# A change to a kernel

A Trainium2 kernel in raw Bass. Each change is traced through the code before it is run; then its result is given, and at the end why.

## The inputs

From the reference program:

~~~python
D_MODEL = 1024
BATCH = 1
SEQ = 256
DEPTH = 2
N_BRANCH = 3
W_BRANCH = 1024
SC_KERNEL = 3
CV_KERNEL = 31
CHUNK = 128
SG_HEADS = 8
SG_HEAD_DIM = W_BRANCH // SG_HEADS
IN_COLS = 7 * W_BRANCH
N_EXPERTS = 16
N_GROUPS = 4
EXPERTS_PER_GROUP = N_EXPERTS // N_GROUPS
TOP_K = 2
D_EXPERT = 512
MOE_BLOCK = 128
ALPHA = (2.0 * DEPTH) ** 0.25
BETA = (8.0 * DEPTH) ** -0.25
LN_EPS = 1e-5
kernel_name = 'hybrid_conv_sgu_moe_deepnorm'
_drawn_inputs = setup_inputs
def setup_inputs(seed: int = 0) -> dict:
    key = jax.random.key(seed)
    ks = jax.random.split(key, 32)
    f32 = jnp.float32
    def nrm(k, shape, s):
        return jax.random.normal(k, shape, f32) * s
    d, wb, e, fe = D_MODEL, W_BRANCH, N_EXPERTS, D_EXPERT
    return {
        'x': nrm(ks[0], (BATCH, SEQ, d), 1.0),
        'c': nrm(ks[1], (BATCH, d), 1.0),
        'w_ada': nrm(ks[2], (DEPTH, d, 6 * d), d ** -0.5),
        'b_ada': nrm(ks[3], (DEPTH, 6 * d), 0.02),
        'w_in': nrm(ks[4], (DEPTH, d, IN_COLS), d ** -0.5),
        'sc_conv': nrm(ks[5], (DEPTH, SC_KERNEL, wb), SC_KERNEL ** -0.5),
        'cv_conv': nrm(ks[6], (DEPTH, CV_KERNEL, wb), CV_KERNEL ** -0.5),
        'cv_conv_b': nrm(ks[7], (DEPTH, wb), 0.02),
        'cv_ln_g': 1.0 + nrm(ks[8], (DEPTH, wb), 0.05),
        'cv_ln_b': nrm(ks[9], (DEPTH, wb), 0.02),
        'sg_ln_g': 1.0 + nrm(ks[10], (DEPTH, wb), 0.05),
        'sg_ln_b': nrm(ks[11], (DEPTH, wb), 0.02),
        'sg_w': nrm(ks[12], (DEPTH, SG_HEADS, CHUNK, CHUNK), CHUNK ** -0.5),
        'sg_b': 1.0 + nrm(ks[13], (DEPTH, SG_HEADS, CHUNK), 0.1),
        'w_branch': nrm(ks[14], (DEPTH, N_BRANCH, wb, d), BETA * wb ** -0.5),
        'w_gate': nrm(ks[15], (DEPTH, d, N_BRANCH, d), d ** -0.5),
        'b_gate': nrm(ks[16], (DEPTH, N_BRANCH, d), 0.02),
        'w_o': nrm(ks[17], (DEPTH, d, d), BETA * d ** -0.5),
        'ln1_g': 1.0 + nrm(ks[18], (DEPTH, d), 0.05),
        'ln1_b': nrm(ks[19], (DEPTH, d), 0.02),
        'w_router': nrm(ks[20], (d, e), d ** -0.5),
        'b_router': nrm(ks[21], (e,), 0.01),
        'w1': nrm(ks[22], (DEPTH, e, d, fe), d ** -0.5),
        'w3': nrm(ks[23], (DEPTH, e, d, fe), d ** -0.5),
        'w2': nrm(ks[24], (DEPTH, e, fe, d), BETA * fe ** -0.5),
        'ln2_g': 1.0 + nrm(ks[25], (DEPTH, d), 0.05),
        'ln2_b': nrm(ks[26], (DEPTH, d), 0.02),
    }
def setup_inputs(seed=0):
    import zlib
    import numpy as np
    out = dict(_drawn_inputs(seed))
    spreads = {}
    factors = {'cv_conv_b': 8.0,
     'cv_ln_g': 8.0,
     'cv_ln_b': 28.603,
     'sg_ln_g': 8.0,
     'sg_ln_b': 42.584,
     'sg_b': 6.463,
     'b_gate': 8.0}
    for name, (base, spread) in spreads.items():
        noise = np.random.default_rng([zlib.crc32(name.encode()), seed]).standard_normal(out[name].shape)
        drawn = base * np.exp(spread * noise) if base else spread * noise
        out[name] = jnp.asarray(drawn.astype(out[name].dtype))
    for name, factor in factors.items():
        out[name] = (out[name] * factor).astype(out[name].dtype)
    return out
~~~

## The kernel

This version passes the check below. Parts that the changes do not touch are left out, as marked.

~~~python
from contextlib import ExitStack
# ... lines 2 to 7 stand in the diff
AX_X = mybir.AxisListType.X
P = 128
DEPTH = 2
D = 1024
T = 256
TT = T // P
KD = D // P
HALF = D // 2
MT = HALF // P
SC_TAPS, CV_TAPS = 3, 31
HEADS = 8
# ... lines 19 to 26 left out
LN_EPS = 1e-5
# ... lines 28 to 33 stand in the diff
SHIFT1, SCALE1, SHIFT2, SCALE2 = 0, 1, 2, 3
# ... lines 35 to 40 left out
ROW_SG, ROW_LN1, ROW_LN2, ROW_GATE = 0, 3, 5, 7
# ... lines 42 to 45 left out
N_CONST = C_IOTA + SLOTS
# ... lines 47 to 68 stand in the diff
    by_act = {8, 9, 12, 13, 2, 3, 10, 11}
    uses = [(("turn1", i), "act" if i % 2 == 0 else "dve") for i in range(KD // 2)]
    for what, n in PE_ORDER:
        if what == "mix":
            uses += [(("mix", i), "dve") for i in range(HEADS // 2)]
        elif what in ("mean", "ada"):
# ... lines 75 to 85 left out
USE = {what: i for i, (what, _) in enumerate(USES)}
# ... lines 87 to 104 stand in the diff
        mod = sb("mod", [P, 4, KD])
# ... lines 106 to 120 left out
        CV_PAD = CV_TAPS - 1
# ... lines 122 to 127 stand in the diff
            at[0] += n
            return shared[:, at[0] - n:at[0]]
        gate_a = part(full).rearrange("p (k t) -> p k t", k=KD)
# ... lines 131 to 149 stand in the diff
        onehot = part(TT * SLOTS).rearrange("p (n s) -> p n s", n=TT)
        iota = part(SLOTS)
# ... lines 152 to 166 left out
        c_ready = sem("c_ready")
        unit_in = [sem(f"unit_in{s}") for s in range(RING)]
        bank_full = sem("bank_full")
        drained = {"act": sem("act_drained"), "dve": sem("dve_drained")}
# ... lines 171 to 176 stand in the diff
        sgw_masked = sem("sgw_masked")
        sgv_ready = sem("sgv_ready")
# ... lines 179 to 186 stand in the diff
        moe_zeroed, pos_step = sem("moe_zeroed"), sem("pos_step")
        xe_ready, pick_ready = sem("xe_ready"), sem("pick_ready")
# ... lines 189 to 195 stand in the diff
        branch_v = w_branch.rearrange("l b (k p) n -> l b p k n", p=P)
# ... lines 197 to 200 left out
        def slot(s, k=KD):
            return ring[:, s, :].rearrange("p (k n) -> p k n", k=k)
        def unit_dram(u, l):
            what, n = UNITS[u]
            cols = lambda i: slice(i * HALF, (i + 1) * HALF)
            if what == "ada":
                if n < NEXT:
                    return ada_v[(l + 1) % DEPTH][:, :, cols(n)]
                return ada_v[l][:, :, cols(n)]
            if what == "in":
                return in_v[l][:, :, cols(n)]
            if what == "gate":
                return gate_v[l][:, :, n[0], cols(n[1])]
            if what == "branch":
                return branch_v[l, n[0]][:, :, cols(n[1])]
            return o_v[l][:, :, cols(n)]
# ... lines 217 to 223 stand in the diff
            what, n = UNITS[u]
            if what == "ada":
                ada_summed(eng, l, n)
            else:
                filled(eng, l, (what, n, 1))
        def filled(eng, l, what):
            eng.wait_ge(bank_full, l * N_USES + (NEXT + USE[what] + 1))
        def after_drain(eng, l, what):
            who, n = DRAINED[what]
            eng.wait_ge(drained[who], l * N_DRAINED[who] + (n + (NEXT if who == "dve" else 0)))
        def bank(what):
            return psum[USE[what] % BANKS]
        block = ctx.enter_context(nc.Block())
        @block.sync
        def _(sp):
# ... lines 239 to 247 left out
            for n in range(NEXT):
                sp.dma_start(slot(n), ada_v[0][:, :, n * HALF:(n + 1) * HALF]).then_inc(unit_in[n], 16)
            with sp.Fori(0, DEPTH) as l:
                for u in range(len(UNITS)):
# ... lines 252 to 270 stand in the diff
                    for q in range(2):
                        n = sp.value_load(blocks_i[0:1, bass.ds(2 * pair + (q - 2), 1)], min_val=1, max_val=T // BLOCK)
                        sp.reg_add(done, done, n)
                        expert(2 * pair + q, 3 * q, lambda _, last_read: sp.wait_ge(last_read, sp.snap(done)))
# ... lines 275 to 281 left out
        def _(pool):
            nc.gpsimd.memset(ones[:], 1.0).then_inc(consts_ready, 1)
            nc.gpsimd.memset(mean_w[:], 1.0 / D).then_inc(consts_ready, 1)
# ... lines 285 to 301 stand in the diff
                pool.dma_start(tri16, consts[:, C_TRI16:C_IOTA].rearrange("p (a b) -> p a b", a=EXPERTS)).then_inc(moe_consts_in, 16)
# ... lines 303 to 307 left out
        def _(act):
# ... lines 309 to 316 left out
            def turn(l, name, which, shift, scale):
                for i in range(0, KD // 2, 2):
                    filled(act, l, (name, i))
                    for j in range(2):
                        k = 2 * i + j
                        ins = nc.scalar.activation(u_ch[:, k, :], bank((name, i))[:, j * T:(j + 1) * T], ACT.Identity,
                                                   bias=mod[:, shift, k:k + 1], scale=mod[:, scale, k:k + 1])
                    ins.then_inc(drained["act"], 1)
            def pairs(l, unit, dst, func):
                for i in range(2):
                    filled(act, l, (*unit, i))
                    nc.scalar.activation(dst(i), bank((*unit, i))[:], func).then_inc(drained["act"], 1)
            def two(buf, col, i):
                k = MT * col + 2 * i
                return buf[:, k:k + 2, :].rearrange("p k t -> p (k t)")
            def gates(l, b, dst, col):
                for i in range(2):
                    filled(act, l, ("gate", (b, col), i))
                    for j in range(2):
                        k = MT * col + 2 * i + j
                        ins = nc.scalar.activation(dst[:, k, :], bank(("gate", (b, col), i))[:, j * T:(j + 1) * T],
                                                   ACT.Sigmoid, bias=chan_at(l, B_GATE + b, k))
                    ins.then_inc(drained["act"], 1)
            def chan_at(l, v, k):
                return chan_sb[:, bass.ds(l, 1), v, k:k + 1].rearrange("p a b -> p (a b)")
# ... lines 342 to 375 stand in the diff
                nc.scalar.activation(r_small[:, 1], r_small[:, 0], ACT.Exp).then_inc(exp_ready, 1)
                for k in range(0, KD, 2):
                    filled(act, l, ("gather", k))
                    nc.scalar.activation(sorted_ch[:, k, 0:SLOTS], bank(("gather", k))[:], ACT.Identity,
                                         bias=mod[:, SHIFT2, k:k + 1],
# ... lines 381 to 383 left out
                def expert(pair, q):
                    e = 2 * pair + q
                    n = act.value_load(blocks_i[0:1, bass.ds(e, 1)], min_val=1, max_val=T // BLOCK)
                    with act.Fori(0, n):
                        b = act.snap(n_blk)
                        act.wait_ge(h1_ready, b + 1)
                        nc.scalar.activation(silu_e, ps_h1[:, 0:T], ACT.Silu).then_inc(silu_ready, 1)
                        act.wait_ge(turn_ready, b + 1)
                        nc.scalar.activation(turned, ps_turn[:], ACT.Copy).then_inc(turned_ready, 1)
                        act.wait_ge(y_ready, b + 1)
                        for h in range(2):
                            ins = nc.scalar.activation(y_two[q * BLOCK:(q + 1) * BLOCK, h * HALF:(h + 1) * HALF],
                                                       ps_y[h * BLOCK:(h + 1) * BLOCK, :], ACT.Copy)
                        ins.then_inc(y_copied, 1)
                        act.reg_add(n_blk, n_blk, 1)
# ... lines 399 to 403 left out
        def _(dve):
# ... lines 405 to 414 left out
            def then(l, ins):
                steps[0] += 1
                ins.then_inc(chain, 1)
                dve.wait_ge(chain, l * DVE_CHAIN + steps[0])
            def drain(ins):
                ins.then_inc(drained["dve"], 1)
# ... lines 421 to 425 left out
            def ada_sums(l, n, w, before, link):
                acc = ada_sum[:, n % 2, :]
                before()
                link(v.tensor_scalar(acc, w[:, 0, :], c_act[:, 0:1], None, ALU.mult))
                for k in range(1, KD):
                    ins = v.scalar_tensor_tensor(out=acc, in0=w[:, k, :], scalar=c_act[:, k:k + 1], in1=acc,
                                                 op0=ALU.mult, op1=ALU.add)
                    if k < KD - 1:
                        link(ins)
                ins.then_inc(ada_ready, 1)
            def ada_unit(l, n):
# ... lines 437 to 443 stand in the diff
                if part in (2, 5):
# ... lines 445 to 451 left out
            def ada_out(l, n):
                filled(dve, l, ("ada", n))
                if ADA_PARTS[n] in (2, 5):
                    dve.wait_ge(gates_in, 16 * (l + 1))
                drain(ada_store((l + 1) % DEPTH if n < NEXT else l, n, bank(("ada", n))))
# ... lines 457 to 483 left out
            def conv3(l, pair):
# ... lines 485 to 490 left out
                for j in range(1, SC_TAPS):
# ... lines 492 to 497 left out
                    dve.wait_ge(chain, l * DVE_CHAIN + steps[0])
            def flat(buf, col, i):
                k = MT * col + 2 * i
# ... lines 501 to 507 stand in the diff
                ins.then_inc(ln_var, 1)
                dve.wait_ge(ln_std, 3 * l + n + 1)
                then(l, v.reciprocal(rstd[:], std[:]))
                dve.wait_ge(rows_in, row_in)
# ... lines 512 to 519 stand in the diff
                steps[0] += 1
                dve.wait_ge(chain, l * DVE_CHAIN + steps[0])
# ... lines 522 to 526 left out
            for n in range(NEXT):
                dve.wait_ge(unit_in[n], 16)
                ada_sums(0, n, slot(n), lambda: dve.wait_ge(bank_full, n - 1) if n >= 2 else None, link_first)
                if n:
                    dve.wait_ge(bank_full, n)
                    drain(ada_store(0, n - 1, psum[n - 1]))
            dve.wait_ge(bank_full, NEXT)
            drain(ada_store(0, NEXT - 1, psum[NEXT - 1]))
            dve.wait_ge(drained["dve"], NEXT)
# ... lines 536 to 542 stand in the diff
                        what = ("in", 6 + col, i)
                        filled(dve, l, what)
                        k = MT * col + 2 * i
                        drain(v.tensor_tensor(cv_in[:, k:k + 2, CV_PAD:CV_PAD + T], ps2(what), flat(glu_sig, col, i), ALU.mult))
                    after_drain(dve, l, ("in", 6 + col, 1))
                    conv31(l, 2 * col, col)
                after_drain(dve, l, ("in", 13, 1))
                for t in range(TT):
# ... lines 551 to 559 stand in the diff
# ... lines 560 to 562 left out
                        drain(v.tensor_tensor(sc_in[:, k:k + 2, SC_PAD:SC_PAD + T], ps2(what), flat(y_a, col, i), ALU.mult))
                    after_drain(dve, l, ("in", 4 + col, 1))
# ... lines 565 to 587 stand in the diff
                    filled(dve, l, what)
                    if i >= 2:
                        dve.wait_ge(yc_ready, (HEADS // 2) * l + i - 1)
                    srow = row_buf[:, 2, :].rearrange("p (h t) -> p h t", h=HEADS)
                    o4 = tmp[:, i % 2, :].rearrange("p (h n t) -> p h n t", h=2, n=TT)
                    drain(v.tensor_tensor(o4, bank(what)[:].rearrange("p (h n t) -> p h n t", h=2, n=TT),
                                          srow[:, 2 * i:2 * i + 2, :].unsqueeze(2).broadcast_to([P, 2, TT, P]), ALU.add))
# ... lines 595 to 610 stand in the diff
                        what = ("branch", (b, col), i)
                        filled(dve, l, what)
                        if first:
                            drain(v.tensor_tensor(flat(merged, col, i), ps2(what), flat(gate, col, i), ALU.mult))
                        else:
                            t2 = tmp[:, i, :].rearrange("p (k t) -> p k t", k=2)
                            drain(v.tensor_tensor(t2, ps2(what), flat(gate, col, i), ALU.mult))
                            after_drain(dve, l, what)
                            ins = v.tensor_tensor(flat(merged, col, i), flat(merged, col, i), t2, ALU.add)
                            if b == 1:
# ... lines 621 to 646 stand in the diff
# ... lines 647 to 762 left out
                for h in range(2):
# ... lines 764 to 770 stand in the diff
            mm = nc.tensor.matmul
# ... lines 772 to 777 left out
            def open_bank(l, what):
                i = USE[what]
                if i >= BANKS:
                    after_drain(pe, l, USES[i - BANKS][0])
                return psum[i % BANKS]
            def fill(what, ins):
                ins.then_inc(bank_full, 1)
            def ada(n, ps):
# ... lines 786 to 788 left out
                else:
# ... lines 790 to 816 stand in the diff
                    for j in range(2):
                        for t in range(TT):
                            ins = nc.tensor.transpose(ps[:, j * T + t * P:j * T + (t + 1) * P],
                                                      x_tok[:, t, (2 * i + j) * P:(2 * i + j + 1) * P], ident[:])
# ... lines 821 to 826 stand in the diff
                pe.wait_ge(ada_ready, n + 1)
                ada(n, psum[n])
            pe.wait_ge(drained["dve"], NEXT)
            with pe.Fori(0, DEPTH) as l:
                pe.wait_ge(ln2_done, l * TT + PRIMED)
                turn(l, "turn1")
                for what, n in PE_ORDER:
                    if what == "mix":
                        pe.wait_ge(sgv_ready, TT * (l + 1))
                        pe.wait_ge(sgw_masked, l + 1)
                        for i in range(HEADS // 2):
                            ps = open_bank(l, ("mix", i))
# ... lines 839 to 844 left out
                    elif what in ("mean", "var"):
                        ps = open_bank(l, (what, 0))
# ... lines 847 to 854 left out
                    elif what == "ada":
                        ps = open_bank(l, (what, n))
# ... lines 857 to 877 stand in the diff
# ... lines 878 to 882 left out
                ps = open_bank(l, ("ranks", 0))
# ... lines 884 to 890 left out
                for k in range(KD):
                    ps = open_bank(l, ("gather", k))
# ... lines 893 to 959 left out
    ada = b_ada.reshape(DEPTH, 6, D)
    chan = np.concatenate([cols(ada[:, [0, 1, 3, 4]]), cols(sc_conv), cols(cv_conv), cols(cv_conv_b),
                           cols(cv_ln_g), cols(cv_ln_b), cols(b_gate)], axis=2)
    rows = np.stack([sg_ln_g, sg_ln_b, sg_b.reshape(DEPTH, D), ln1_g, ln1_b, ln2_g, ln2_b, ada[:, 2], ada[:, 5]], axis=1)
# ... lines 964 to 985 left out
~~~

## The check

Each version is built for the chip and then run in the instruction-level simulator with its race detector on. The run must end, and the outputs must be finite and agree with the reference within bounds. A version can fail by a data race, a semaphore race, a deadlock, NaN or inf, wrong values, a read of memory that it has not written, or a refusal by the build. The simulator fills memory that was never written with NaN and refuses most reads of bytes that still belong to an earlier tile. The race detector takes semaphore waits and drains, with what follows from them, as order. Queue order serves between TensorE's matmuls and transposes, except in the row-tile case below; on another engine it does not order a compute instruction's write after an earlier compute instruction's read, whatever the distance. It also counts as data races, when nothing orders them, two engines on one PSUM bank and 32-partition quadrant, reads included; two matmuls from different row tiles of one tiling mode into one bank and quadrant; and two Pool instructions in which different Q7 cores both read or both write the same 16 partitions, the cores being counted from each operand's start partition. A wait on an engine's compute instruction covers its earlier compute instructions. Most reads of SBUF or PSUM bytes last written under another tensor's name are refused, padding included.

## Change 1, to the kernel above

~~~diff
--- before.py
+++ after.py
@@ -2,6 +2,7 @@
 import concourse.bass as bass
 from concourse import mybir
 F32 = mybir.dt.float32
+F32R = mybir.dt.float32r
 I32 = mybir.dt.int32
 ALU = mybir.AluOpType
 ACT = mybir.ActivationFunctionType
@@ -28,6 +29,9 @@
 PRIMED = 1
 BIG = 4096.0
 RING = 6
+RAW = 4
+CHUNKS = 4
+KC = KD // CHUNKS
 SLOT = KD * HALF
 BANKS = 8
 BANK = 512
@@ -47,22 +51,23 @@
 ADA_PARTS = [0, 0, 1, 1, 2, 2, 3, 3, 4, 4, 5, 5]
 NEXT = 4
 UNITS = [("in", 8), ("in", 6), ("in", 9), ("in", 7),
-         ("in", 12), ("in", 13), ("ada", 4), ("in", 2), ("ada", 5), ("in", 4),
-         ("in", 3), ("in", 5), ("in", 0), ("ada", 6), ("in", 1), ("ada", 7),
-         ("in", 10), ("ada", 8), ("in", 11), ("ada", 9),
-         ("gate", (0, 0)), ("ada", 10), ("gate", (0, 1)), ("ada", 11), ("gate", (2, 0)), ("gate", (2, 1)),
-         ("branch", (0, 0)), ("branch", (0, 1)), ("ada", 0), ("ada", 1), ("gate", (1, 0)), ("gate", (1, 1)),
-         ("branch", (2, 0)), ("branch", (2, 1)), ("ada", 2), ("ada", 3), ("branch", (1, 0)), ("branch", (1, 1)),
-         ("o", 0), ("o", 1)]
+         ("in", 12), ("in", 13), ("in", 2), ("in", 4), ("in", 3), ("ada", 4),
+         ("in", 5), ("ada", 5), ("in", 0), ("in", 1), ("in", 10), ("in", 11),
+         ("gate", (0, 0)), ("ada", 6), ("gate", (0, 1)), ("ada", 7), ("gate", (2, 0)), ("ada", 8), ("gate", (2, 1)),
+         ("branch", (0, 0)), ("ada", 9), ("branch", (0, 1)), ("ada", 10), ("gate", (1, 0)), ("ada", 11),
+         ("gate", (1, 1)), ("branch", (2, 0)), ("ada", 0), ("branch", (2, 1)), ("ada", 1), ("branch", (1, 0)),
+         ("ada", 2), ("branch", (1, 1)), ("ada", 3), ("o", 0), ("o", 1)]
+PRODUCTS = [u for u in UNITS if u[0] != "ada"]
 PE_ORDER = [("in", 8), ("in", 6), ("in", 9), ("in", 7), ("in", 12), ("in", 13), ("in", 2), ("in", 4), ("in", 3),
-            ("ada", 4), ("ada", 5), ("in", 5), ("in", 0), ("in", 1), ("in", 10), ("in", 11), ("mean", 0),
-            ("ada", 6), ("ada", 7), ("mix", 0), ("gate", (0, 0)), ("var", 0), ("gate", (0, 1)), ("ada", 8), ("ada", 9),
-            ("gate", (2, 0)), ("gate", (2, 1)), ("ada", 10), ("ada", 11), ("branch", (0, 0)), ("branch", (0, 1)),
-            ("gate", (1, 0)), ("ada", 0), ("ada", 1), ("gate", (1, 1)), ("branch", (2, 0)), ("branch", (2, 1)),
-            ("branch", (1, 0)), ("ada", 2), ("ada", 3), ("branch", (1, 1)), ("o", 0), ("o", 1)]
+            ("in", 5), ("in", 0), ("ada", 4), ("ada", 5), ("in", 1), ("in", 10), ("in", 11), ("mix", 0),
+            ("gate", (0, 0)), ("mean", 0), ("gate", (0, 1)), ("ada", 6), ("ada", 7), ("gate", (2, 0)), ("var", 0),
+            ("gate", (2, 1)), ("branch", (0, 0)), ("ada", 8), ("ada", 9), ("branch", (0, 1)),
+            ("gate", (1, 0)), ("gate", (1, 1)), ("ada", 10), ("ada", 11), ("branch", (2, 0)), ("ada", 0), ("ada", 1),
+            ("branch", (2, 1)), ("branch", (1, 0)), ("ada", 2), ("ada", 3), ("branch", (1, 1)), ("o", 0), ("o", 1)]
+assert PRODUCTS == [u for u in PE_ORDER if u in PRODUCTS]
 ADA_ORDER = [n for what, n in PE_ORDER if what == "ada"]
 UNIT = {u: i for i, u in enumerate(UNITS)}
-MIX = [len(range(s, len(UNITS), RING)) for s in range(RING)]
+MIX = [len(range(s, len(UNITS), RAW)) if s < RAW else 0 for s in range(RING)]
 MOE_PAIRS = EXPERTS // 2
 PER_SLOT = [m + MOE_PAIRS for m in MIX]
 def bank_uses():
@@ -87,18 +92,25 @@
 N_USES = len(USES)
 N_DRAINED = {e: sum(w == e for _, w in USES) for e in ("act", "dve")}
 DRAINED = {what: (e, sum(w == e for _, w in USES[:i + 1])) for i, (what, e) in enumerate(USES)}
-DVE_CHAIN = 186
+DVE_CHAIN = 187
 def build(nc, x, c_cols, w_ada, w_in, w_gate, w_branch, w_o, w1, w3, w2, w_router, b_router,
           sg_wt, chan, rows, consts, out):
     ctx = ExitStack()
     with ctx:
         def sb(name, shape, dt=F32):
             return ctx.enter_context(nc.sbuf_tensor(name, shape, dt))
+        def next_base():
+            return -(-nc.sbuf_base // 32) * 32
+        def split_part(name, base, shape):
+            return nc.alloc_sbuf_tensor_at(name, shape, F32R, offset=base)
         def sem(name):
             return ctx.enter_context(nc.semaphore(name))
+        ring_base = next_base()
         ring = sb("ring", [P, RING, SLOT])
         x_tok = sb("x_tok", [P, TT, D])
+        u_base = next_base()
         u_ch = sb("u_ch", [P, KD, T])
+        rows_base = next_base()
         row_buf = sb("row_buf", [P, 3, D])
         gate_row = sb("gate_row", [P, 2, D])
         chan_sb = sb("chan_sb", [P, DEPTH, N_CHAN, KD])
@@ -122,6 +134,7 @@
         SC_PAD = SC_TAPS - 1
         cv_in_n, sc_in_n, full = KD * (T + CV_PAD), KD * (T + SC_PAD), KD * T
         shared_n = 5 * full + cv_in_n + sc_in_n + 2 * BANK + HEADS * P
+        shared_base = next_base()
         shared = sb("shared", [P, shared_n])
         at = [0]
         def part(n):
@@ -131,19 +144,34 @@
         sc_part = part(sc_in_n)
         sc_in = sc_part.rearrange("p (k t) -> p k t", k=KD)
         gate_b = sc_part[:, 0:full].rearrange("p (k t) -> p k t", k=KD)
+        ya_base = shared_base + 4 * at[0]
         y_a = part(full).rearrange("p (k t) -> p k t", k=KD)
+        cv_base = shared_base + 4 * at[0]
         cv_part = part(cv_in_n)
         cv_in = cv_part.rearrange("p (k t) -> p k t", k=KD)
-        cv_sq = cv_part[:, 0:full].rearrange("p (k t) -> p k t", k=KD)
+        yb_base = shared_base + 4 * at[0]
         y_b = part(full).rearrange("p (k t) -> p k t", k=KD)
+        yc_base = shared_base + 4 * at[0]
         y_c = part(full).rearrange("p (k t) -> p k t", k=KD)
+        sg_base = shared_base + 4 * at[0]
         sg_flat = part(full)
         sg_v = sg_flat.rearrange("p (n c) -> p n c", n=TT)
         merged = sg_flat.rearrange("p (k t) -> p k t", k=KD)
         tmp = part(2 * BANK).rearrange("p (b n) -> p b n", b=2)
-        sg_wm = part(HEADS * P).rearrange("p (h t) -> p h t", h=HEADS)
+        wm_part = part(HEADS * P)
+        sg_wm = wm_part.rearrange("p (h t) -> p h t", h=HEADS)
+        sg_rows = sc_part[:, 0:2 * D].rearrange("p (v d) -> p v d", v=2)
         glu_sig = gate_a
-        cv_mean, cv_std, cv_rstd = (cv_part[:, i * T:(i + 1) * T] for i in range(3))
+        cv_sq = merged
+        cv_std, cv_rstd = wm_part[:, 0:T], wm_part[:, T:2 * T]
+        w_lo = split_part("w_lo", ring_base, [P, RAW, KD, HALF])
+        w_hi = split_part("w_hi", ring_base + 4 * RAW * SLOT, [P, RING - RAW, KD, HALF])
+        u_lo = split_part("u_lo", u_base, [P, KD, T])
+        u_hi = split_part("u_hi", rows_base, [P, KD, T])
+        ya_lo, yb_lo, yc_lo, merged_lo = (split_part(n, b, [P, KD, T]) for n, b in (
+            ("ya_lo", ya_base), ("yb_lo", yb_base), ("yc_lo", yc_base), ("merged_lo", sg_base)))
+        cv_hi = split_part("cv_hi", cv_base, [P, KD, T])
+        yb_hi = split_part("yb_hi", ya_base, [P, KD, T])
         at[0] = 0
         SORTED = SLOTS + BLOCK
         sorted_ch = part(KD * SORTED).rearrange("p (k s) -> p k s", k=KD)
@@ -171,6 +199,9 @@
         chain = sem("chain")
         first_chain = sem("first_chain")
         ada_ready = sem("ada_ready")
+        w_hi_ready, w_lo_ready, w_read = sem("w_hi_ready"), sem("w_lo_ready"), sem("w_read")
+        u_hi_ready, u_lo_ready = sem("u_hi_ready"), sem("u_lo_ready")
+        y_hi_ready, y_lo_ready = sem("y_hi_ready"), sem("y_lo_ready")
         conv_step = sem("conv_step")
         rows_in, gates_in, sgw_in, moe_consts_in = sem("rows_in"), sem("gates_in"), sem("sgw_in"), sem("moe_consts_in")
         pads_ready = sem("pads_ready")
@@ -179,8 +210,8 @@
         ln_var, ln_std = sem("ln_var"), sem("ln_std")
         ln1_done = sem("ln1_done")
         yc_ready = sem("yc_ready")
-        cv_ready, cv_centred, cv_squared, cv_normed, yb_ready = (
-            sem("cv_ready"), sem("cv_centred"), sem("cv_squared"), sem("cv_normed"), sem("yb_ready"))
+        cv_squared, cv_normed, yb_ready = (
+            sem("cv_squared"), sem("cv_normed"), sem("yb_ready"))
         merged_ready = sem("merged_ready")
         max_ready, exp_ready = sem("max_ready"), sem("exp_ready")
         mask_ready, onehot_ready, blocks_ready = sem("mask_ready"), sem("onehot_ready"), sem("blocks_ready")
@@ -189,7 +220,7 @@
         h1_ready, h3_ready, silu_ready, hid_ready = sem("h1_ready"), sem("h3_ready"), sem("silu_ready"), sem("hid_ready")
         turn_ready, turned_ready, y_ready, y_copied = sem("turn_ready"), sem("turned_ready"), sem("y_ready"), sem("y_copied")
         moe_ready, ln2_done, out_done = sem("moe_ready"), sem("ln2_done"), sem("out_done")
-        passed = {e: sem(f"passed_{e}") for e in ("SP", "Pool", "DVE")}
+        passed = {e: sem(f"passed_{e}") for e in ("SP", "Pool", "DVE", "Activation")}
         ada_v = w_ada.rearrange("l (k p) n -> l p k n", p=P)
         in_v = w_in.rearrange("l (k p) n -> l p k n", p=P)
         gate_v = w_gate.rearrange("l (k p) b n -> l p k b n", p=P)
@@ -217,7 +248,11 @@
         def alone(eng):
             eng.sem_inc(passed[eng.engine.name], 1)
         def unit_loaded(eng, l, u):
-            eng.wait_ge(unit_in[u % RING], 16 * (l * PER_SLOT[u % RING] + (u // RING + 1 + (u % RING < NEXT))))
+            eng.wait_ge(unit_in[u % RAW], 16 * (l * PER_SLOT[u % RAW] + (u // RAW + 2)))
+        def chunk(c):
+            return slice(c * KC, (c + 1) * KC)
+        def w_raw(u):
+            return slot(u % RAW)
         def ada_summed(eng, l, n):
             eng.wait_ge(ada_ready, len(ADA_PARTS) * l + (NEXT + ADA_ORDER.index(n) + 1))
         def unit_read(eng, l, u):
@@ -252,19 +287,24 @@
                     if u < NEXT:
                         sp.wait_ge(ada_ready, len(ADA_PARTS) * l + u + 1)
                         alone(sp)
-                    if u < RING:
+                    if u < RAW:
                         sp.wait_ge(y_ready, sp.snap(done))
                     else:
-                        unit_read(sp, l, u - RING)
+                        unit_read(sp, l, u - RAW)
                     alone(sp)
-                    sp.dma_start(slot(u % RING), unit_dram(u, l)).then_inc(unit_in[u % RING], 16)
+                    sp.dma_start(w_raw(u), unit_dram(u, l)).then_inc(unit_in[u % RAW], 16)
+                def mixer_left(s, _):
+                    if s < RAW:
+                        unit_read(sp, l, max(range(s, len(UNITS), RAW)))
+                    else:
+                        unit_read(sp, l, UNIT[PRODUCTS[s - RING]])
                 def expert(e, s0, wait):
                     for i, (src, k) in enumerate(((w1_v, KD), (w3_v, KD), (w2_v, KE))):
                         wait(s0 + i, (h1_ready, h3_ready, y_ready)[i])
                         alone(sp)
                         sp.dma_start(slot(s0 + i, k), src[l, e]).then_inc(unit_in[s0 + i], 16)
                 for e in range(2):
-                    expert(e, 3 * e, lambda s, _: unit_read(sp, l, max(range(s, len(UNITS), RING))))
+                    expert(e, 3 * e, mixer_left)
                 sp.wait_ge(blocks_ready, l + 1)
                 alone(sp)
                 with sp.Fori(1, MOE_PAIRS) as pair:
@@ -285,17 +325,27 @@
             nc.gpsimd.memset(eps[:], LN_EPS).then_inc(consts_ready, 1)
             with pool.Fori(0, DEPTH) as l:
                 pool.wait_ge(ln2_done, l * TT + PRIMED)
-                pool.dma_start(row_buf[:, 0:3, :], rows[l, ROW_SG:ROW_SG + 3].partition_broadcast(P)).then_inc(rows_in, 16)
+                pool.dma_start(sg_rows, rows[l, ROW_SG:ROW_SG + 2].partition_broadcast(P)).then_inc(rows_in, 16)
+                pool.dma_start(row_buf[:, 2, :], rows[l, ROW_SG + 2].partition_broadcast(P)).then_inc(rows_in, 16)
                 pool.dma_start(gate_row[:, :, :], rows[l, ROW_GATE:ROW_GATE + 2].partition_broadcast(P)).then_inc(gates_in, 16)
                 pool.dma_start(sg_wm, sg_wt[l]).then_inc(sgw_in, 16)
                 nc.gpsimd.memset(cv_in[:, :, 0:CV_PAD], 0.0).then_inc(pads_ready, 1)
-                nc.gpsimd.memset(sc_in[:, :, 0:SC_PAD], 0.0).then_inc(pads_ready, 1)
-                pool.wait_ge(sgw_in, 16 * (l + 1))
-                alone(pool)
-                nc.gpsimd.affine_select(out=sg_wm, in_=sg_wm, compare_op=ALU.is_ge, fill=0.0, base=0,
-                                        pattern=[[0, HEADS], [1, P]], channel_multiplier=-1).then_inc(sgw_masked, 1)
-                pool.wait_ge(yc_ready, (HEADS // 2) * (l + 1))
-                pool.dma_start(row_buf[:, 0:2, :], rows[l, ROW_LN1:ROW_LN1 + 2].partition_broadcast(P)).then_inc(rows_in, 16)
+                for m, unit in enumerate(PRODUCTS):
+                    u = UNIT[unit]
+                    unit_loaded(pool, l, u)
+                    alone(pool)
+                    for c in range(CHUNKS):
+                        pool.wait_ge(w_hi_ready, l * (len(PRODUCTS) * CHUNKS) + (m * CHUNKS + c + 1))
+                        nc.gpsimd.tensor_tensor(w_lo[:, u % RAW, chunk(c), :], w_raw(u)[:, chunk(c), :],
+                                                w_hi[:, m % 2, chunk(c), :], ALU.subtract).then_inc(w_lo_ready, 1)
+                    if m == 2:
+                        pool.wait_ge(sgw_in, 16 * (l + 1))
+                        alone(pool)
+                        nc.gpsimd.affine_select(out=sg_wm, in_=sg_wm, compare_op=ALU.is_ge, fill=0.0, base=0,
+                                                pattern=[[0, HEADS], [1, P]], channel_multiplier=-1).then_inc(sgw_masked, 1)
+                    if unit == ("branch", (2, 1)):
+                        filled(pool, l, ("gate", (1, 1), 1))
+                        pool.dma_start(row_buf[:, 0:2, :], rows[l, ROW_LN1:ROW_LN1 + 2].partition_broadcast(P)).then_inc(rows_in, 16)
                 pool.wait_ge(ln1_done, TT * (l + 1))
                 pool.dma_start(row_buf[:, 0:2, :], rows[l, ROW_LN2:ROW_LN2 + 2].partition_broadcast(P)).then_inc(rows_in, 16)
                 pool.dma_start(iota, consts[:, C_IOTA:C_IOTA + SLOTS]).then_inc(moe_consts_in, 16)
@@ -342,34 +392,91 @@
             def deviation(l, n):
                 act.wait_ge(ln_var, 3 * l + n + 1)
                 nc.scalar.activation(std[:], aggr[:, :, 1], ACT.Sqrt, bias=eps[:, 0:1]).then_inc(ln_std, 1)
+            def split_unit(l, m):
+                if m >= len(PRODUCTS):
+                    return
+                u = UNIT[PRODUCTS[m]]
+                unit_loaded(act, l, u)
+                alone(act)
+                for c in range(CHUNKS):
+                    if m >= 2:
+                        if c < CHUNKS - 1:
+                            act.wait_ge(w_read, l * (len(PRODUCTS) * (CHUNKS - 1)) + ((m - 2) * (CHUNKS - 1) + c + 1))
+                        else:
+                            filled(act, l, (*PRODUCTS[m - 2], 1))
+                    nc.scalar.activation(w_hi[:, m % 2, chunk(c), :], w_raw(u)[:, chunk(c), :], ACT.Copy).then_inc(w_hi_ready, 1)
+            def ahead(l, unit):
+                split_unit(l, PRODUCTS.index(unit) + 2)
             with act.Fori(0, DEPTH) as l:
+                split_unit(l, 0)
+                split_unit(l, 1)
                 turn(l, "turn1", 0, SHIFT1, SCALE1)
-                pairs(l, ("in", 8), lambda i: two(glu_sig, 0, i), ACT.Sigmoid)
-                pairs(l, ("in", 9), lambda i: two(glu_sig, 1, i), ACT.Sigmoid)
                 for h in range(2):
+                    after_drain(act, l, ("turn1", 2 * h))
+                    after_drain(act, l, ("turn1", 2 * h + 1))
+                    k = slice(h * MT, (h + 1) * MT)
+                    nc.scalar.activation(u_hi[:, k, :], u_ch[:, k, :], ACT.Copy).then_inc(u_hi_ready, 1)
+                for col in range(2):
+                    ahead(l, ("in", 8 + col))
+                    pairs(l, ("in", 8 + col), lambda i: two(glu_sig, col, i), ACT.Sigmoid)
+                    ahead(l, ("in", 6 + col))
+                for h in range(2):
+                    ahead(l, ("in", 12 + h))
                     pairs(l, ("in", 12 + h), lambda i: sg_v[:, i, h * HALF:(h + 1) * HALF], ACT.Gelu_apprx_tanh)
+                ahead(l, ("in", 2))
+                pairs(l, ("in", 2), lambda i: two(y_a, 0, i), ACT.Copy)
+                ahead(l, ("in", 4))
+                ahead(l, ("in", 3))
+                pairs(l, ("in", 3), lambda i: two(y_a, 1, i), ACT.Copy)
                 deviation(l, 0)
+                ahead(l, ("in", 5))
+                ahead(l, ("in", 0))
+                ahead(l, ("in", 1))
                 for col in range(2):
-                    pairs(l, ("in", 2 + col), lambda i: two(y_a, col, i), ACT.Copy)
+                    ahead(l, ("in", 10 + col))
+                    pairs(l, ("in", 10 + col), lambda i: two(y_c, col, i), ACT.Gelu_apprx_tanh)
                 for col in range(2):
-                    pairs(l, ("in", 10 + col), lambda i: two(y_c, col, i), ACT.Gelu_apprx_tanh)
-                act.wait_ge(cv_centred, l + 1)
+                    ahead(l, ("gate", (0, col)))
+                    gates(l, 0, gate_a, col)
+                after_drain(act, l, ("mean", 0))
+                filled(act, l, ("mix", HEADS // 2 - 1))
+                alone(act)
                 nc.scalar.activation(cv_sq, y_b, ACT.Square).then_inc(cv_squared, 1)
-                gates(l, 0, gate_a, 0)
+                ahead(l, ("gate", (2, 0)))
+                after_drain(act, l, ("in", 1, 1))
+                alone(act)
+                nc.scalar.activation(cv_hi[:], y_a, ACT.Copy).then_inc(y_hi_ready, 1)
+                gates(l, 2, gate_b, 0)
                 filled(act, l, ("var", 0))
                 nc.scalar.activation(cv_std, bank(("var", 0))[:, 0:T], ACT.Sqrt, bias=eps[:, 0:1]).then_inc(drained["act"], 1)
-                gates(l, 0, gate_a, 1)
-                after_drain(act, l, ("in", 1, 1))
-                gates(l, 2, gate_b, 0)
+                ahead(l, ("gate", (2, 1)))
                 gates(l, 2, gate_b, 1)
+                ahead(l, ("branch", (0, 0)))
                 act.wait_ge(cv_normed, l + 1)
                 for k in range(KD):
                     ins = nc.scalar.activation(y_b[:, k, :], y_b[:, k, :], ACT.Silu, bias=chan_at(l, CV_LB, k),
                                                scale=chan_at(l, CV_G, k))
                 ins.then_inc(yb_ready, 1)
+                ahead(l, ("branch", (0, 1)))
+                filled(act, l, ("branch", (0, 1), 1))
+                act.wait_ge(yc_ready, (HEADS // 2) * (l + 1))
+                alone(act)
+                nc.scalar.activation(cv_hi[:], y_c, ACT.Copy).then_inc(y_hi_ready, 1)
+                act.wait_ge(yb_ready, l + 1)
+                nc.scalar.activation(yb_hi[:], y_b, ACT.Copy).then_inc(y_hi_ready, 1)
                 after_drain(act, l, ("branch", (0, 1), 1))
-                gates(l, 1, gate_a, 0)
-                gates(l, 1, gate_a, 1)
+                alone(act)
+                for col in range(2):
+                    ahead(l, ("gate", (1, col)))
+                    gates(l, 1, gate_a, col)
+                ahead(l, ("branch", (2, 0)))
+                ahead(l, ("branch", (2, 1)))
+                filled(act, l, ("branch", (2, 1), 1))
+                for col in range(2):
+                    ahead(l, ("branch", (1, col)))
+                    act.wait_ge(merged_ready, 2 * (KD // MT) * l + 2 * (col + 1))
+                    k = slice(col * MT, (col + 1) * MT)
+                    nc.scalar.activation(cv_hi[:, k, :], merged[:, k, :], ACT.Copy).then_inc(y_hi_ready, 1)
                 deviation(l, 1)
                 turn(l, "turn2", 0, SHIFT2, SCALE2)
                 act.wait_ge(max_ready, l + 1)
@@ -437,7 +544,7 @@
                 u = UNIT[("ada", n)]
                 unit_loaded(dve, l, u)
                 i = ADA_ORDER.index(n)
-                ada_sums(l, n, slot(u % RING), lambda: filled(dve, l, ("ada", ADA_ORDER[i - 2])) if i >= 2 else None,
+                ada_sums(l, n, w_raw(u), lambda: filled(dve, l, ("ada", ADA_ORDER[i - 2])) if i >= 2 else None,
                          lambda ins: then(l, ins))
             def ada_store(l, n, ps):
                 part, half = ADA_PARTS[n], n % 2
@@ -501,7 +608,7 @@
                 return buf[:, k:k + 2, :]
             def ps2(what):
                 return bank(what)[:].rearrange("p (k t) -> p k t", k=2)
-            def norm_rows(l, n, buf, row_in, signal, gain=0):
+            def norm_rows(l, n, buf, gain, bias, row_in, signal):
                 alone(dve)
                 for t in range(TT):
                     ins = v.bn_aggr(aggr[:, t, :], stats[:, t].rearrange("p h s -> p (h s)"))
@@ -512,8 +619,8 @@
                 for t in range(TT):
                     then(l, v.tensor_scalar(buf[:, t, :], buf[:, t, :], aggr[:, t, 0:1], rstd[:, t:t + 1],
                                             ALU.subtract, ALU.mult))
-                    then(l, v.tensor_tensor(buf[:, t, :], buf[:, t, :], row_buf[:, 0, :], ALU.mult))
-                    v.tensor_tensor(buf[:, t, :], buf[:, t, :], row_buf[:, 1, :], ALU.add).then_inc(signal, 1)
+                    then(l, v.tensor_tensor(buf[:, t, :], buf[:, t, :], gain, ALU.mult))
+                    v.tensor_tensor(buf[:, t, :], buf[:, t, :], bias, ALU.add).then_inc(signal, 1)
             def residual(l, ps, gate, t, h):
                 xs = x_tok[:, t, h * HALF:(h + 1) * HALF]
                 v.tensor_tensor(tmp[:, 0, :], ps[:], gate_row[:, gate, h * HALF:(h + 1) * HALF], ALU.mult).then_inc(chain, 1)
@@ -536,7 +643,14 @@
             with dve.Fori(0, DEPTH) as l:
                 steps[0] = 0
                 turn(l, "turn1", SHIFT1, SCALE1)
-                dve.wait_ge(pads_ready, 2 * (l + 1))
+                for h in range(2):
+                    dve.wait_ge(u_hi_ready, 2 * l + (h + 1))
+                    k = slice(h * MT, (h + 1) * MT)
+                    v.tensor_tensor(u_lo[:, k, :], u_ch[:, k, :], u_hi[:, k, :], ALU.subtract).then_inc(u_lo_ready, 1)
+                def split(nth, lo, full, hi):
+                    dve.wait_ge(y_hi_ready, 5 * l + (nth + 1))
+                    v.tensor_tensor(lo, full, hi, ALU.subtract).then_inc(y_lo_ready, 1)
+                dve.wait_ge(pads_ready, l + 1)
                 for col in range(2):
                     after_drain(dve, l, ("in", 8 + col, 1))
                     for i in range(2):
@@ -551,9 +665,11 @@
                     for h in range(2):
                         ins = v.bn_stats(stats[:, t, h, :], sg_v[:, t, h * HALF:(h + 1) * HALF])
                 then(l, ins)
-                norm_rows(l, 0, sg_v, 48 * l + 16, sgv_ready)
+                norm_rows(l, 0, sg_v, sg_rows[:, 0, :], sg_rows[:, 1, :], 64 * l + 32, sgv_ready)
                 ada_unit(l, 4)
                 ada_unit(l, 5)
+                dve.wait_ge(sgv_ready, TT * (l + 1))
+                then(l, v.memset(sc_in[:, :, 0:SC_PAD], 0.0))
                 for col in range(2):
                     after_drain(dve, l, ("in", 2 + col, 1))
                     for i in range(2):
@@ -565,23 +681,16 @@
                     conv31(l, 2 * col + 1, 2 + col)
                     for i in range(2):
                         conv3(l, 2 * col + i)
-                    if col == 0:
-                        ada_out(l, 4)
-                        ada_out(l, 5)
                 for col in range(2):
                     for i in range(2):
                         what = ("in", col, i)
                         filled(dve, l, what)
                         drain(v.tensor_tensor(flat(y_a, col, i), ps2(what), flat(y_a, col, i), ALU.mult))
+                    if col == 0:
+                        ada_out(l, 4)
+                        ada_out(l, 5)
                 ada_unit(l, 6)
                 ada_unit(l, 7)
-                filled(dve, l, ("mean", 0))
-                drain(v.tensor_copy(cv_mean, bank(("mean", 0))[:, 0:T]))
-                after_drain(dve, l, ("mean", 0))
-                v.tensor_tensor(y_b, y_b, cv_mean.unsqueeze(1).broadcast_to([P, KD, T]), ALU.subtract).then_inc(cv_centred, 1)
-                ada_out(l, 6)
-                ada_out(l, 7)
-                ada_unit(l, 8)
                 after_drain(dve, l, ("in", 11, 1))
                 for i in range(HEADS // 2):
                     what = ("mix", i)
@@ -595,16 +704,16 @@
                     after_drain(dve, l, what)
                     yc = y_c[:, 2 * i:2 * i + 2, :].rearrange("p k t -> p (k t)")
                     v.tensor_tensor(yc, yc, tmp[:, i % 2, :], ALU.mult).then_inc(yc_ready, 1)
-                ada_unit(l, 9)
+                filled(dve, l, ("mean", 0))
+                drain(v.tensor_tensor(y_b, y_b, bank(("mean", 0))[:, 0:T].unsqueeze(1).broadcast_to([P, KD, T]), ALU.subtract))
+                ada_out(l, 6)
+                ada_out(l, 7)
+                ada_unit(l, 8)
+                split(0, ya_lo[:], y_a, cv_hi[:])
                 after_drain(dve, l, ("var", 0))
                 then(l, v.reciprocal(cv_rstd, cv_std))
                 v.tensor_tensor(y_b, y_b, cv_rstd.unsqueeze(1).broadcast_to([P, KD, T]), ALU.mult).then_inc(cv_normed, 1)
-                ada_out(l, 8)
-                ada_out(l, 9)
-                ada_unit(l, 10)
-                ada_unit(l, 11)
-                ada_out(l, 10)
-                ada_out(l, 11)
+                ada_unit(l, 9)
                 def branch(b, gate, col, first=False):
                     after_drain(dve, l, ("gate", (b, col), 1))
                     for i in range(2):
@@ -621,26 +730,37 @@
                                 ins.then_inc(merged_ready, 1)
                             else:
                                 then(l, ins)
-                for col in range(2):
-                    branch(0, gate_a, col, True)
+                branch(0, gate_a, 0, True)
+                ada_out(l, 8)
+                ada_out(l, 9)
+                branch(0, gate_a, 1, True)
+                split(1, yc_lo[:], y_c, cv_hi[:])
+                split(2, yb_lo[:], y_b, yb_hi[:])
+                ada_unit(l, 10)
+                ada_unit(l, 11)
+                ada_out(l, 10)
+                ada_out(l, 11)
+                branch(2, gate_b, 0)
                 ada_unit(l, 0)
                 ada_unit(l, 1)
                 ada_out(l, 0)
                 ada_out(l, 1)
-                for col in range(2):
-                    branch(2, gate_b, col)
+                branch(2, gate_b, 1)
                 ada_unit(l, 2)
                 ada_unit(l, 3)
-                branch(1, gate_a, 0)
-                ada_out(l, 2)
-                ada_out(l, 3)
-                branch(1, gate_a, 1)
+                for col in range(2):
+                    branch(1, gate_a, col)
+                    k = slice(col * MT, (col + 1) * MT)
+                    split(3 + col, merged_lo[:, k, :], merged[:, k, :], cv_hi[:, k, :])
+                    if col == 0:
+                        ada_out(l, 2)
+                        ada_out(l, 3)
                 for h in range(2):
                     for t in range(TT):
                         filled(dve, l, ("o", h, t))
                         drain(residual(l, bank(("o", h, t)), 0, t, h))
                 after_drain(dve, l, ("o", 1, 1))
-                norm_rows(l, 1, x_tok, 48 * l + 32, ln1_done)
+                norm_rows(l, 1, x_tok, row_buf[:, 0, :], row_buf[:, 1, :], 64 * l + 48, ln1_done)
                 turn(l, "turn2", SHIFT2, SCALE2)
                 def small(i):
                     return r_small[:, i]
@@ -764,7 +884,7 @@
                     for t in range(TT):
                         ins = residual(l, moe_sum[t][h], 1, t, h)
                 then(l, ins)
-                norm_rows(l, 2, x_tok, 48 * l + 48, ln2_done)
+                norm_rows(l, 2, x_tok, row_buf[:, 0, :], row_buf[:, 1, :], 64 * l + 64, ln2_done)
                 assert steps[0] == DVE_CHAIN, steps[0]
         @block.tensor
         def _(pe):
@@ -790,27 +910,28 @@
                     for m in range(MT):
                         ins = mm(ps[:, m:m + 1], acc[:, m * P:(m + 1) * P], ones[:, 0:1], start=True, stop=True)
                 ins.then_inc(bank_full, 1)
-            def channel_major(l, unit, src):
-                u = UNIT[unit]
-                unit_loaded(pe, l, u)
-                w = slot(u % RING)
-                for i in range(2):
-                    ps = open_bank(l, (*unit, i))
-                    for j in range(2):
-                        m = 2 * i + j
-                        for k in range(KD):
-                            ins = mm(ps[:, j * T:(j + 1) * T], w[:, k, m * P:(m + 1) * P], src[:, k, :],
-                                     start=(k == 0), stop=(k == KD - 1))
-                    fill((*unit, i), ins)
-            def token_major(l, unit, src):
-                u = UNIT[unit]
-                unit_loaded(pe, l, u)
-                w = slot(u % RING)
-                for t in range(TT):
-                    ps = open_bank(l, (*unit, t))
-                    for k in range(KD):
-                        ins = mm(ps[:], src[:, k, t * P:(t + 1) * P], w[:, k, :], start=(k == 0), stop=(k == KD - 1))
-                    fill((*unit, t), ins)
+            def product(l, unit, hi, lo, tokens_still=False, part_ready=None):
+                u, m = UNIT[unit], PRODUCTS.index(unit)
+                banks = [open_bank(l, (*unit, i)) for i in range(2)]
+                wh, wl = w_hi[:, m % 2], w_lo[:, u % RAW]
+                for c in range(CHUNKS):
+                    if part_ready:
+                        part_ready(c)
+                    pe.wait_ge(w_lo_ready, l * (len(PRODUCTS) * CHUNKS) + (m * CHUNKS + c + 1))
+                    for i in range(2):
+                        for j in range(1 if tokens_still else 2):
+                            for k in range(c * KC, (c + 1) * KC):
+                                for n, (w, a) in enumerate(((wh, hi), (wh, lo), (wl, hi))):
+                                    flags = dict(start=(k == 0 and n == 0 and j == 0), stop=(k == KD - 1 and n == 2), skip_group_check=True)
+                                    if tokens_still:
+                                        ins = mm(banks[i][:], a[:, k, i * P:(i + 1) * P], w[:, k, :], **flags)
+                                    else:
+                                        at_m = 2 * i + j
+                                        ins = mm(banks[i][:, j * T:(j + 1) * T], w[:, k, at_m * P:(at_m + 1) * P], a[:, k, :], **flags)
+                        if c == CHUNKS - 1:
+                            fill((*unit, i), ins)
+                    if c < CHUNKS - 1:
+                        ins.then_inc(w_read, 1)
             def turn(l, name):
                 for i in range(KD // 2):
                     ps = open_bank(l, (name, i))
@@ -821,6 +942,16 @@
                     fill((name, i), ins)
                 after_drain(pe, l, (name, KD // 2 - 2))
                 after_drain(pe, l, (name, KD // 2 - 1))
+            def u_ready(l):
+                def wait(c):
+                    if c % (CHUNKS // 2) == 0:
+                        pe.wait_ge(u_lo_ready, 2 * l + (c // (CHUNKS // 2) + 1))
+                return wait
+            def merged_split(l):
+                def wait(c):
+                    if c % (CHUNKS // 2) == 0:
+                        pe.wait_ge(y_lo_ready, 5 * l + (c // (CHUNKS // 2) + 4))
+                return wait
             pe.wait_ge(consts_ready, 3)
             pe.wait_ge(params_in, 16 * 7)
             for n in range(NEXT):
@@ -857,21 +988,16 @@
                         ada_summed(pe, l, n)
                         ada(n, ps)
                     elif what == "in":
-                        (token_major if n >= 12 else channel_major)(l, (what, n), u_ch)
+                        product(l, (what, n), u_hi, u_lo, tokens_still=n >= 12,
+                                part_ready=u_ready(l) if n == 8 else None)
                     elif what == "gate":
-                        channel_major(l, (what, n), u_ch)
+                        product(l, (what, n), u_hi, u_lo)
                     elif what == "branch":
-                        if n == (0, 0):
-                            after_drain(pe, l, ("in", 1, 1))
-                        if n == (1, 0):
-                            pe.wait_ge(yb_ready, l + 1)
-                        if n == (2, 0):
-                            pe.wait_ge(yc_ready, (HEADS // 2) * (l + 1))
-                        channel_major(l, (what, n), (y_a, y_b, y_c)[n[0]])
+                        if n[1] == 0:
+                            pe.wait_ge(y_lo_ready, 5 * l + {0: 1, 2: 2, 1: 3}[n[0]])
+                        product(l, (what, n), yb_hi if n[0] == 1 else cv_hi, (ya_lo, yb_lo, yc_lo)[n[0]])
                     else:
-                        if n == 0:
-                            pe.wait_ge(merged_ready, 2 * (KD // MT) * (l + 1))
-                        token_major(l, (what, n), merged)
+                        product(l, (what, n), cv_hi, merged_lo, tokens_still=True, part_ready=merged_split(l) if n == 0 else None)
                 pe.wait_ge(ln1_done, TT * (l + 1))
                 turn(l, "turn2")
                 ps = open_bank(l, ("logits", 0))
~~~

### Trace

**1. Hunks in order.**
- Names: `F32R`, `RAW=4`, `CHUNKS=4`, `KC=2`.
- `UNITS`, `PE_ORDER` reordered; `PRODUCTS` added; `MIX` counts slots 0..3; `DVE_CHAIN` 186→187.
- F32R tensors at fixed offsets: `w_lo`/`w_hi` over `ring`, `u_lo` over `u_ch`, `u_hi` over `row_buf`, `ya_lo yb_lo yc_lo merged_lo cv_hi yb_hi` over `shared`. `cv_sq` moves to `merged`, `cv_std`/`cv_rstd` to `wm_part`, `sg_rows` to `sc_part`.
- Semaphores: `w_*`, `u_*`, `y_*` added; `cv_ready`, `cv_centred` removed.
- SP: four raw slots, `mixer_left`. Pool: subtracts, moved row DMAs. ACT: hi splits. DVE: lo splits, moved `ada_*`, `sc_in` pad memset. PE: `product`.

**2. Counts.** `UNITS` has 28 products and 12 ada, so 40, ten per raw slot. Slots 0..3 are primed once, so unit 0 waits 32, unit 39 waits 16·11 at l=0, matching `u // RAW + 2`. `MIX`=[10,10,10,10,0,0] and each MoE pair adds one per slot. The expert waits on `unit_in` are left out. `DVE_CHAIN`: the only new `then` is the pad memset, +1.

**3. Can `w_hi` be overwritten early?** m=0,1 take ring slots 4,5 with no `w_read` wait. At l=1, `unit_loaded(act, l, u)` follows SP's `sp.wait_ge(y_ready, sp.snap(done))`, so the expert reads of slots 4,5 are over. For m=2, c=0 waits `w_read` ≥ 1, given by product 0's chunk 0 after both banks; c=3 waits `filled(PRODUCTS[0], 1)`. m=27 waits 25·3+1 and so on: PE gives three per product. The buffer is free each time.

**4. `w_lo` over raw.** Pool writes chunk c after `w_hi_ready` m·4+c+1, so ACT has read that chunk. PE waits `w_lo_ready` for the same number, which also covers Pool's read of `w_hi`. SP reloads slot u%4 only after `unit_read(u-4)`: second bank filled, or ada summed. Experts: slots 4,5 wait on `PRODUCTS[-2]`, `[-1]`, that is m=26 and 27, at `w_hi` halves 0 and 1. That agrees.

**5. `u_hi`/`u_lo`.** `u_hi` is 2048 floats, exactly rows 0 and 1 of `row_buf`; row 2 survives for `srow`. ACT waits turns 0,1 and then 2,3, from both drain semaphores, before each half. DVE writes `u_lo` after `u_hi_ready`. LN1 rows land only after `filled(pool, l, ("gate", (1, 1), 1))`, the last product that reads `u_hi`. The next layer's `u_hi` write follows turn1, which PE starts after `ln2_done`, so the LN2 row reads precede it. `turn2` rewrites `u_ch` under its own name before it is read.

**6. PSUM flags.** `start` is set only at k=0, n=0, j=0. The PSUM page of the Trainium skill says such a matmul clears bits across the bank on the quadrants written, and that a later one without the flag overwrites where bits are clear. So j=1 overwrites its own columns, and chunks 1..3 accumulate. Bank 0 is filled after its last k, and bank 1's matmuls then touch another bank. Both operands are F32R; widths are 256 or 512, within a bank.

**7. Does the drain order match `USES`?** DVE: in6, in7, in4, in5, in0, ada4, ada5, in1, mix×4, mean, ada6, ada7, branch(0,0), ada8, ada9, branch(0,1), ada10, ada11, branch(2,0), ada0, ada1, branch(2,1), branch(1,0), ada2, ada3, branch(1,1). `PE_ORDER` restricted to DVE gives the same list, with o0 and o1 after it, which DVE also drains last. ACT: in8, 9, 12, 13, 2, 3, 10, 11, gate00, gate01, gate20, var, gate21, gate10, gate11. Same again.

**8. Does the new coupling deadlock?** `ahead` calls split m=2..27 in order. Each waits for product m−2, whose hi was split two calls earlier. Tight spots:
- ada4 is use 26 and needs use 18 (in4) drained; DVE drains it after `norm_rows`, which needs `deviation(l, 0)`. ACT issues that after waiting only for in3, whose bank needs in12. In4's own bank needs in7, drained by DVE before the norm.
- Unit 13 (in1) needs ada4 summed; ACT first asks for it after `deviation`.
- Unit 25 (branch01) needs ada8 summed; DVE does `ada_unit(l, 8)` before `split(0)`, so ACT in `ahead(gate21)` gets it.
- Unit 30 (branch20) needs ada10 summed, after `split(2)`. ACT gives y_hi 2 and 3 before `ahead(gate10)`.
- Unit 39 needs ada2 summed, before branch(1,0) on DVE.
- ada2 and ada3 need branch(2,0) drained; branch(1,1) needs ada0 and ada1, both drained earlier.

No cycle appears.

**9. The y splits.** `y_hi_ready` goes y_a, y_c, y_b, merged 0, merged 1; DVE's `split(0..4)` has that order, and PE waits 1, 2, 3, 4, 5. `cv_hi` overwrites `cv_in` after in1's drain, behind the convolutions on DVE. Its second content (y_c) and `yb_hi` over `ya_lo` wait `filled branch(0,1)`; its third waits `filled branch(2,1)`. The readers are done each time.

**10. Moved buffers.** `sg_rows` is read by the first norm; the pad memset waits `sgv_ready`. Both row DMAs total 32 before `64 * l + 32`, so row 2 has landed as well. `cv_sq` over `sg_v` waits the last mix fill and mean's drain; `merged` is first written after var's drain. `cv_std` over `sg_wm` follows var, hence the mixes.

**11. DVE write after read on `tmp`.** Branch(2) follows the mix multiplies through `yc_ready`, ACT, then `split(1)`. Branch(1,1) rewrites `tmp` after branch(1,0)'s adds; `split(3)` waits for ACT, which waited `merged_ready`. The o residual is covered by `split(4)` and PE. Queue order alone is never the closer.

**12. Names and hidden parts.** `cv_in`, `y_a`, `sg_v` and `u_ch` are fully rewritten under their own names in layer 1. Whether the MoE views read unwritten bytes of `shared`, now last written as `yc_lo` and the like, lies in left-out lines. So does any use of `cv_ready`. Neither is guessed at. F32R outputs of a Pool or DVE subtract: the Trainium skill does not state a ban.

**13. Weighing.** No fault follows from the printed lines. The riskiest access is ACT's rewriting of `cv_hi` and `yb_hi` over live operands, closed by `filled(act, l, ("branch", (0, 1), 1))` and its (2,1) twin. The remaining risk is name overlap in the unseen MoE code. The forecast is a pass.

Verdict before the run: it passes the check (chance of passing: 76 in 100).

### Result

The version passed the check.

## Why change 1 passed

A near version failed with a data race:

~~~text
PsumBankConflict: PSUM bank conflict (core 0): PE WRITE(bank2) and the earlier DVE READ(bank2) both use PSUM bank 2, partitions 0-31, and nothing orders them: the earlier instruction is DVE instruction #357 and engine PE is only synchronized with DVE instructions through #355.
Prior Instruction I-3740 : DVE TensorTensor wait:S[gates_in]>=R[DVE_tmp_3737] out=[dt.float32@gate_row_set:[[2048, 128], [1, 512]]] in=[dt.float32@bank2_set:[[512, 128], [1, 512]], dt.float32@gate_row_set:[[2048, 128], [1, 512]]] op=AluOpType.add  update:S[dve_drained]++1
[cut]
~~~

From that version to this one:

~~~diff
--- before.py
+++ after.py
@@ -687,6 +687,7 @@
                         filled(dve, l, what)
                         drain(v.tensor_tensor(flat(y_a, col, i), ps2(what), flat(y_a, col, i), ALU.mult))
-                ada_out(l, 4)
-                ada_out(l, 5)
+                    if col == 0:
+                        ada_out(l, 4)
+                        ada_out(l, 5)
                 ada_unit(l, 6)
                 ada_unit(l, 7)
@@ -922,5 +923,5 @@
                             for k in range(c * KC, (c + 1) * KC):
                                 for n, (w, a) in enumerate(((wh, hi), (wh, lo), (wl, hi))):
-                                    flags = dict(start=(k == 0 and n == 0), stop=(k == KD - 1 and n == 2), skip_group_check=True)
+                                    flags = dict(start=(k == 0 and n == 0 and j == 0), stop=(k == KD - 1 and n == 2), skip_group_check=True)
                                     if tokens_still:
                                         ins = mm(banks[i][:], a[:, k, i * P:(i + 1) * P], w[:, k, :], **flags)
~~~

The easiest place to break is the DVE drain order, because the DVE drain semaphore is one running count. `after_drain` waits for a bank's position among that engine's entries of `USES`, whichever instruction supplied the increments, so DVE must drain in `PE_ORDER` order. The code fixes that order as `("in", 0), ("ada", 4), ("ada", 5), ("in", 1)`, and `if col == 0:` puts both `ada_out` calls between the two columns.

The near version called them after both columns. `("ada", 4)` is use 26, bank 2. The next user of bank 2 is use 34, `("mix", 0)`, which `open_bank` makes wait for ada 4's count. There the first drain of `("in", 1)` met that count. This fits the message: PE was ordered only through #355, while the bank 2 reader, #357, waits on `gates_in`, as ada 4 does. The PE write is likely mix 0, since the message does not name it.

The other differing line is `and j == 0`. Without it, column half j=1 clears the whole bank's written bits within chunk 0, after half j=0 has written there. By the PSUM page's rule, chunk 1 then overwrites half j=0's partial sum. The run stopped at the race, before the outputs were compared.

On a chip. No chip run of this version is shown, and a pass in the simulator leaves that open.

The trace in hindsight. The forecast was right. Step 7 decided it: its DVE list, with ada4 and ada5 between in0 and in1, is the order whose breach raced in the near version. It did not say that a misplaced drain would satisfy an earlier bank's count. Step 6 closed the second differing line, the single `start` per bank. Step 12 rested on left-out lines, for the MoE views of `shared` and any use of `cv_ready`; the pass settles both for the simulator. It also settles that the build accepts F32R outputs from Pool and DVE.

To carry over. When drains of several PSUM banks share one counting semaphore, check that the draining engine issues them in the order the counts assume, because a later bank's drain can satisfy an earlier bank's wait. When accumulation is chunked across two column halves of one bank, check that only the first matmul in the bank carries the start flag.
